# A change to a kernel

A Trainium2 kernel in Tile. Each change is traced through the code before it is run; then its result is given, and at the end why.

## The inputs

From the reference program:

~~~python
D_MODEL = 1024
BATCH = 1
SEQ = 512
DEPTH = 1
CHUNK = 64
N_MEM = 256
EPS = 1e-6
NEG_INF = -1e30
N_NORMS = 6
BRANCH_DIM = D_MODEL // 2
N_BRANCH = 3
HEAD_DIM = 64
A_Q_HEADS = BRANCH_DIM // HEAD_DIM
A_KV_HEADS = 2
A_GROUP = A_Q_HEADS // A_KV_HEADS
A_Q_DIM = A_Q_HEADS * HEAD_DIM
A_KV_DIM = A_KV_HEADS * HEAD_DIM
WINDOW = 128
WINDOW_CHUNKS = WINDOW // CHUNK
ATT_BLOCK = 128
SGU_CHUNK = 128
SGU_GROUPS = 4
SGU_DIM = BRANCH_DIM
SGU_GROUP_DIM = SGU_DIM // SGU_GROUPS
POOL_WINDOWS = (2, 4, 8, 16)
POOL_GROUPS = 4
POOL_DIM = BRANCH_DIM
POOL_GROUP_DIM = POOL_DIM // POOL_GROUPS
IN_SIZES = (A_Q_DIM, A_KV_DIM, A_KV_DIM, SGU_DIM, SGU_DIM, POOL_DIM, N_BRANCH * D_MODEL)
IN_DIM = A_Q_DIM + 2 * A_KV_DIM + 2 * SGU_DIM + POOL_DIM + N_BRANCH * D_MODEL
MEM_HEADS = 4
MEM_HEAD_DIM = 128
MEM_DIM = MEM_HEADS * MEM_HEAD_DIM
D_FF = 4 * D_MODEL
kernel_name = "hybrid_gated_parallel_streaming_trunk"
_drawn_inputs = setup_inputs
def setup_inputs(seed: int = 0) -> dict:
    key = jax.random.key(seed)
    ks = jax.random.split(key, 20)
    f32 = jnp.float32
    def dense(k, shape, fan_in):
        return jax.random.normal(k, shape, f32) * (fan_in ** -0.5)
    return {
        "x": jax.random.normal(ks[0], (BATCH, SEQ, D_MODEL), f32),
        "mem": jax.random.normal(ks[1], (BATCH, N_MEM, D_MODEL), f32),
        "g_norm": 1.0 + 0.1 * jax.random.normal(ks[2], (DEPTH, N_NORMS, D_MODEL), f32),
        "g_mem": 1.0 + 0.1 * jax.random.normal(ks[3], (DEPTH, D_MODEL), f32),
        "w_in": dense(ks[4], (DEPTH, D_MODEL, IN_DIM), D_MODEL),
        "attn_sinks": 0.5 * jax.random.normal(ks[5], (DEPTH, A_Q_HEADS), f32),
        "w_spatial": dense(ks[6], (DEPTH, SGU_GROUPS, SGU_CHUNK, SGU_CHUNK), SGU_CHUNK),
        "b_spatial": 1.0 + 0.1 * jax.random.normal(ks[7], (DEPTH, SGU_GROUPS, SGU_CHUNK), f32),
        "g_sgu": 1.0 + 0.1 * jax.random.normal(ks[8], (DEPTH, SGU_DIM), f32),
        "w_pool": dense(ks[9], (DEPTH, POOL_GROUPS, POOL_GROUP_DIM, POOL_GROUP_DIM), POOL_GROUP_DIM),
        "pool_scale": 1.0 + 0.1 * jax.random.normal(ks[10], (DEPTH, POOL_DIM), f32),
        "w_branch": dense(ks[11], (DEPTH, N_BRANCH, BRANCH_DIM, D_MODEL), BRANCH_DIM),
        "w_out": dense(ks[12], (DEPTH, D_MODEL, D_MODEL), D_MODEL),
        "w_q_mem": dense(ks[13], (DEPTH, D_MODEL, MEM_DIM), D_MODEL),
        "w_kv_mem": dense(ks[14], (DEPTH, D_MODEL, 2 * MEM_DIM), D_MODEL),
        "w_o_mem": dense(ks[15], (DEPTH, MEM_DIM, D_MODEL), MEM_DIM),
        "w_up": dense(ks[16], (DEPTH, D_MODEL, D_FF), D_MODEL),
        "w_down": dense(ks[17], (DEPTH, D_FF, D_MODEL), D_FF),
    }
def setup_inputs(seed=0):
    import zlib
    import numpy as np
    out = dict(_drawn_inputs(seed))
    spreads = {}
    factors = {'attn_sinks': 23.983}
    for name, (base, spread) in spreads.items():
        noise = np.random.default_rng([zlib.crc32(name.encode()), seed]).standard_normal(out[name].shape)
        drawn = base * np.exp(spread * noise) if base else spread * noise
        out[name] = __import__('jax').numpy.asarray(drawn.astype(out[name].dtype))
    for name, factor in factors.items():
        out[name] = (out[name] * factor).astype(out[name].dtype)
    return out
~~~

## The kernel

This version passes the check below. Parts that the changes do not touch are left out, as marked.

~~~python
import math
from contextlib import ExitStack
import numpy as np
import concourse.bass as bass
import concourse.tile as tile
from concourse import mybir
from concourse._compat import with_exitstack
F32 = mybir.dt.float32
F32R = mybir.dt.float32r
AF = mybir.ActivationFunctionType
ALU = mybir.AluOpType
AX = mybir.AxisListType
P = 128
D = 1024
S = 512
NT = S // P
KD = D // P
HALF = 256
M = 256
EPS = 1e-6
NEG = -8e30
NSLOT, NHALF, NBIG = 29, 9, 8
NRING = 6
WARM = 10
LAG = 2
FILL0 = 2
AHEAD = 4
UPK, UP0 = 4, 5
NPAIR = (2, 4, 4, 4)
FIRST = (0, 4, 12, 20, 28)
T_Q = 0
T_K = T_Q + 4
T_V = T_K + 1
T_SV = T_V + 1
T_SU = T_SV + 4
T_PC = T_SU + 4
T_GATE = T_PC + 4
T_BR = T_GATE + 24
T_OUT = T_BR + 12
T_QM = T_OUT + 8
T_KM = T_QM + 4
T_VM = T_KM + 4
T_OM = T_VM + 4
T_UP = T_OM + 4
T_DN = T_UP + 32
START = (T_K, T_V, T_Q)
N_W = T_DN + 32
C_ID, C_MA, C_M0, C_RC = 0, 128, 384, 640
C_N = 672
V_G, V_GM, V_PS = 0, 48, 56
V_N = 60
@with_exitstack
def trunk(ctx: ExitStack, tc: tile.TileContext, xT, xt0, memT, wst, cst, vec, rows, wsp, wpl, out):
    nc = tc.nc
    tn = ctx.enter_context(tc.tile_pool(name="tn", bufs=1))
    per = ctx.enter_context(tc.tile_pool(name="per", bufs=1))
    wp = ctx.enter_context(tc.tile_pool(name="wp", bufs=1))
    sl = ctx.enter_context(tc.tile_pool(name="sl", bufs=1))
    cp = ctx.enter_context(ExitStack())
    pp = cp.enter_context(tc.tile_pool(name="pp", bufs=8, space=bass.MemoryType.PSUM))
    cs = per.tile([P, C_N], F32, name="cs")
    vc = per.tile([P, 64], F32, name="vc")[:, :V_N]
    ident = cs[:, C_ID:C_ID + P]
    ones = tn.tile([P, 1], F32, name="ones")
    mhalf = tn.tile([P, 4], F32, name="mhalf")
    def slot(name, dt=F32, shape=None):
        return sl.tile(shape or [P, S], dt, name=name, tag="slot", bufs=NSLOT)
    late, extra = [], []
    def half(name):
        return late[1].tile([P, HALF], F32, name=name, tag="half", bufs=NHALF)
    def tiny(name, bufs=3):
        return tn.tile([P, 4], F32, name=name, tag=name, bufs=bufs)
    def pair(name, shape=None):
        return slot(name + "h", F32R, shape), slot(name + "l", F32R, shape)
    def pair_of(pool, name):
        return tuple(pool.tile([P, S], F32R, name=name + z, tag="act", bufs=2 * KD) for z in "hl")
    def bank(name="ps"):
        return pp.tile([P, 512], F32, name=name, tag="ps")
    keep = tc.keep_in_program_order
    def mm(*args, **kw):
        keep(nc.tensor.matmul(*args, **kw))
    def turn(o, i):
        keep(nc.tensor.transpose(o, i, ident))
    wdma = {}
    nparts = [0]
    def parts_of(name, shape=None):
        nparts[0] += 1
        more = nparts[0] % (NRING + len(extra))
        pool, n = (extra[more], 1) if more < len(extra) else (wp, NRING)
        return tuple(pool.tile(shape or [P, 1024], F32R, name=f"w{c}{name}", tag=f"w{c}", bufs=n) for c in ("hi", "lo"))
    nraw = [0]
    def wraw(i):
        nraw[0] += 1
        pool = late[0] if len(extra) > 1 and nraw[0] % 2 else wp
        return pool.tile([P, 1024], F32, name=f"wraw{i}", tag="wraw", bufs=2)
    def wtiles(i):
        return wraw(i), *parts_of(i)
    def wtile(i, fence=()):
        raw, hi, lo = wtiles(i)
        wdma[i] = nc.sync.dma_start(raw, wst[i]).ins
        with ExitStack() as c:
            for ins in fence:
                c.enter_context(tc.issue_after(ins))
            split(hi, lo, raw)
        return hi, lo
    def after(i, dst, src):
        with tc.issue_after(wdma[i]):
            nc.sync.dma_start(dst, src)
    def free(ins):
        return ins
    def split(hi, lo, src, order=free):
        return (order(nc.scalar.copy(hi, src)).ins,
                order(nc.vector.tensor_tensor(lo, src, hi.bitcast(F32), op=ALU.subtract)).ins)
    def split_scaled(hi, lo, src, g, order=free):
        order(nc.scalar.activation(hi, src, AF.Identity, scale=g))
        order(nc.vector.scalar_tensor_tensor(lo, src, g, hi.bitcast(F32), op0=ALU.mult, op1=ALU.subtract))
    def mm3(o, a, b, first, last):
        mm(o, lhsT=a[0], rhs=b[0], start=first, stop=False)
        mm(o, lhsT=a[0], rhs=b[1], start=False, stop=False)
        mm(o, lhsT=a[1], rhs=b[0], start=False, stop=last)
    def blk(w, j, n=P):
        return tuple(z[:, j * n:(j + 1) * n] for z in w)
    def cut(act, lo, hi):
        return tuple(z[:, lo:hi] for z in act)
    def halfcut(hf):
        return hf * HALF, (hf + 1) * HALF
    def gemm(w, act, j0, nk, ps, lo=0, hi=S):
        for k in range(nk):
            mm3(ps, blk(w, j0 + k), cut(act[k], lo, hi), k == 0, k == nk - 1)
    def sqacc(sacc, src, first, n, eng=None, order=free):
        if first:
            order(nc.scalar.activation(sacc, src, AF.Square))
        else:
            sq = half("sq") if n == HALF else slot("sq")
            order(nc.scalar.activation(sq, src, AF.Square))
            order((eng or nc.vector).tensor_tensor(sacc, sacc, sq, op=ALU.add))
    class Rstd:
        def __init__(self, sacc, n, dim=D):
            self.t = n // P
            ps = bank()
            for i in range(self.t):
                mm(ps[:, i:i + 1], lhsT=sacc[:, i * P:(i + 1) * P], rhs=ones, start=True, stop=True)
            ms, self.rs = tiny("ms"), tiny("rs", 4)
            nc.vector.tensor_scalar(ms[:, :self.t], ps[:, :self.t], 1.0 / dim, EPS, op0=ALU.mult, op1=ALU.add)
            nc.gpsimd.tensor_tensor(self.rs[:, :self.t], ms[:, :self.t], mhalf[:, :self.t], op=ALU.pow)
        def spread(self):
            ps = bank()
            for i in range(self.t):
                mm(ps[:, i * P:(i + 1) * P], lhsT=self.rs[:, i:i + 1].broadcast_to([P, P]), rhs=ident,
                   start=True, stop=True)
            return ps[:, :self.t * P]
        def copied(self):
            n = self.t * P
            t = half("rb") if n == HALF else slot("rb")
            self.end = nc.vector.tensor_copy(t, self.spread()).ins
            return t
    with ExitStack() as c1:
        a = c1.enter_context(tc.tile_pool(name="a", bufs=1))
        def whole(name, dt=F32, shape=None):
            return a.tile(shape or [P, 4, HALF], dt, name=name, tag="s", bufs=8)
        rows2 = [a.tile([P, 2, S], F32, name=f"xr{i}", tag="wq", bufs=4) for i in range(4)]
# ... lines 162 to 170 left out
        sink = tn.tile([P, 8], F32, name="sink")
# ... lines 172 to 196 left out
        def block(i, w=None, fence=()):
            ps = bank()
            gemm(w or wtile(i, fence), xg, 0, KD, ps)
            return ps
        def scaled(ps, name):
            t = slot(name)
            nc.vector.tensor_tensor(t, ps, rb0, op=ALU.mult)
            return t
# ... lines 205 to 213 left out
        def slot1(name, dt=F32, shape=None):
            return a.tile(shape or [P, S], dt, name=name, tag="slot1", bufs=4)
# ... lines 216 to 224 left out
        def quad(name, dt=F32R):
            return a.tile([P, 4, S], dt, name=name, tag="y", bufs=4)
        yah, yal = quad("yah"), quad("yal")
        nsink = tn.tile([P, 8], F32, name="nsink")
# ... lines 229 to 233 left out
        def products(n):
            ks = max(n - 1, 0) * P
            ps = {(h, bp): bank() for bp in range(2) for h in range(2)}
            for b in range(4):
                for x, y, z in ((0, 0, 0), (0, 1, 1), (1, 0, 2)):
                    for h in range(2):
                        r = slice(h * 64, (h + 1) * 64)
                        mm(ps[h, b // 2][:, b % 2 * 256:(b % 2 + 1) * 256], lhsT=q[b][x][r, n * P:(n + 1) * P],
                           rhs=kk[y][r, ks:ks + 256], start=z == 0, stop=z == 2)
            for h in range(2):
                raws[2 * n + h] = [ps[h, bp] for bp in range(2)]
        def scores(i):
# ... lines 246 to 255 left out
            sk = sink[:, 4 * h:4 * h + 4]
            nc.vector.scalar_tensor_tensor(ng, mx, -0.125, nsink[:, 4 * h:4 * h + 4], op0=ALU.mult, op1=ALU.min)
            maxed[i] = nc.vector.tensor_tensor(es, sk, ng, op=ALU.add).ins
            for b in range(4):
                z = prob[i][:, b, :]
                nc.scalar.activation(z, z, AF.Exp, bias=ng[:, b:b + 1], scale=0.125, accum_out=den[:, b:b + 1])
            exps.append(nc.scalar.activation(es, es, AF.Exp).ins)
            stats[i] = es, den, rd
        def normalised(i):
            es, den, rd = stats[i]
            nc.vector.tensor_tensor(den, den, es, op=ALU.add)
            nc.vector.reciprocal(rd, den)
            for b in range(4):
                z = prob[i][:, b, :]
                nc.scalar.activation(z, z, AF.Identity, scale=rd[:, b:b + 1])
        def turned(i):
            n, h = units[i]
            ptr[i] = tuple(whole(f"t{i}{z}", F32R, [P, 2, S]) for z in "hl")
            for kb in range(2 if n else 1):
                pt = bank()
                for b in range(4):
                    turn(pt[:, b * P:(b + 1) * P], prob[i][:, b, kb * P:(kb + 1) * P])
                ends[i] = split(*(z[:, kb, :] for z in ptr[i]), pt)
        def mixed(i):
            n, h = units[i]
            r = slice(h * 64, (h + 1) * 64)
            ks = max(n - 1, 0)
            po = bank()
            nb = 2 if n else 1
            for kb in range(nb):
                mm3(po, (vh[:, ks + kb, :], vl[:, ks + kb, :]), tuple(z[:, kb, :] for z in ptr[i]), kb == 0, kb == nb - 1)
            po4 = po[r].rearrange("p (b i) -> p b i", b=4)
            split(yah[r, :, n * P:(n + 1) * P], yal[r, :, n * P:(n + 1) * P], po4)
        def fence(j):
            i = j - FILL0 - AHEAD
            if i >= 0:
                return exps[min(i, len(exps) - 1)], maxed[min(i, len(exps) - 1)]
            return qend if j > 1 else (r0.end,)
        ssv = tn.tile([P, NT], F32, name="ssv")
        vn, wsv = [], []
        def vgate(t):
            if not wsv:
                wsv.extend(wtile(T_SV + i, fence(8 + i)) for i in range(4))
            ps = bank()
            for k in range(KD):
                mm3(ps, cut(xg[k], t * P, (t + 1) * P), blk(wsv[k // 2], k % 2, 512), k == 0, k == KD - 1)
            vn.append(ps)
        def vgelu(t):
            gv = slot1(f"gv{t}")
            nc.scalar.activation(gv, vn[t], AF.Gelu_apprx_tanh, scale=r0.rs[:, t:t + 1])
            nc.scalar.activation(slot("sq"), gv, AF.Square, accum_out=ssv[:, t:t + 1])
            vn[t] = gv
        c, u = quad("c", F32), quad("u", F32)
        def into(z, g, i, j):
            nc.vector.tensor_tensor(z[:, g, :], block(i, None, fence(j)), rb0, op=ALU.mult)
# ... lines 311 to 323 left out
        fill = [lambda g=g: into(c, g, T_PC + g, g) for g in range(4)] + [
            lambda g=g: into(u, g, T_SU + g, 4 + g) for g in range(4)] + [lambda t=t: vgate(t) for t in range(NT)]
        for i in range(len(units) + LAG):
            if i == 0:
                for _ in range(FILL0):
                    fill.pop(0)()
            if i < len(units):
                if i % 2 == 0:
                    products(i // 2)
                scores(i)
            if 1 <= i <= len(units):
                normalised(i - 1)
            if i >= LAG:
# ... lines 337 to 365 left out
        def sub(o, p, q):
            nc.vector.tensor_tensor(o, p, q, op=ALU.subtract)
        def add(o, p, q):
            nc.vector.tensor_tensor(o, p, q, op=ALU.add)
        def mul(o, p, q):
            nc.vector.tensor_tensor(o, p, q, op=ALU.mult)
        def each(y):
            return [tuple(z[:, b, :] for z in y) for b in range(4)]
        ys = {0: each((yah, yal))}
        ncr = tn.tile([P, NT], F32, name="nrs")
        nc.vector.tensor_scalar_mul(ncr, r0.rs, -1.0)
        xs = {i: tuple(whole(f"x{i}{z}", F32R) for z in "hl") for i in (5, 7, 6, 3)}
        def quarters(j):
            lo, hi = rows2[j], rows2[2 + j]
            with tc.issue_after(exps[-1]):
                for i in range(2):
                    for r, k in ((lo, 2 * j + i), (hi, 4 + 2 * j + i)):
                        nc.scalar.activation(r[:, i, :], r[:, i, :], AF.Identity, scale=vc[:, V_G + k:V_G + k + 1])
            a0, a1, b0, b1 = lo[:, :, :HALF], lo[:, :, HALF:], hi[:, :, :HALF], hi[:, :, HALF:]
            def cast(i, src, sign=None):
                h, l = (z[:, 2 * j:2 * j + 2, :] for z in xs[i])
                if sign:
                    split_scaled(h, l, src, sign)
                else:
                    split(h, l, src)
# ... lines 391 to 397 left out
            cast(3, b0)
        def block_of(i, j, tb):
            t = slice(tb * P, (tb + 1) * P)
            if i in xs:
                return tuple(z[:, j, t] for z in xs[i])
            hf, k = {1: (0, j), 2: (0, 4 + j), 4: (1, 4 + j)}[i]
            return tuple(z[:, hf * HALF + tb * P:hf * HALF + (tb + 1) * P] for z in xg[k])
        wq, sg, acc, pss = {}, {}, {}, {}
        def quarter(n, ab, of="wq"):
            got = []
            for pp in range(2):
                t = (a.tile([P, 1024], F32, name=f"wq{ab}", tag="wq", bufs=4) if of == "wq" else wraw(f"q{ab}"))
                nc.sync.dma_start(t, wst[T_GATE + 8 * n + 2 * ab + pp])
                got.append(t)
            return got
        def gathered(n):
            wq[0], wq[1] = quarter(n, 0), quarter(n, 1)
        def plus(q, n, ab):
            for pp in range(2):
                nc.gpsimd.dma_start(q[pp], wst[T_GATE + 8 * n + 2 * ab + pp], accum_op=ALU.add)
        def gready(n, i):
# ... lines 419 to 441 left out
            if i == 5:
                plus(wq[0], n, 3)
                plus(wq[1], n, 3)
            if i == 4 and n < 2:
                gathered(n + 1)
            return ws
        GROUP = {1: "y", 6: "y", 7: "y", 4: "y", 5: "z", 3: "z", 2: "x"}
        AT = {1: (0, 0), 2: (0, 0), 6: (0, 1), 3: (0, 1), 7: (1, 1), 4: (1, 0)}
        def gproduct(n, i, ws):
            for tb in range(2):
                g = GROUP[i]
                if i in (1, 5, 2):
                    pss[g, tb] = bank()
                ps = pss[g, tb]
                for j in range(4):
                    x1, w1 = block_of(i, j, tb), cut(ws[j // 2], j % 2 * 512, j % 2 * 512 + 512)
                    for z, (p1, q1) in enumerate(((0, 0), (0, 1), (1, 0))):
                        mm(ps, lhsT=x1[p1], rhs=w1[q1], start=i in (1, 5, 2) and j == 0 and z == 0,
                           stop=j == 3 and z == 2, skip_group_check=i not in (1, 5, 2))
                if i == 5:
                    continue
                hf, cc = AT[i]
                t = 2 * hf + tb
                if i in (1, 6, 7, 4):
                    sg[t, cc] = (slot1 if cc == hf else slot)(f"g{t}{cc}")
                z = sg[t, cc]
                if i in (1, 6, 7):
                    nc.scalar.copy(z, ps)
                if i == 2:
                    add(z, z, ps)
                if i == 7:
                    add(z, z, pss["z", tb])
                if i == 3:
                    add(z, z, ps)
                if i in (2, 3, 4, 7):
                    nc.scalar.activation(z, ps if i == 4 else z, AF.Sigmoid, scale=(ncr if cc else r0.rs)[:, t:t + 1])
                    if n == 0:
                        mul(acc[t, cc], acc[t, cc], z)
        def bunit(n, cc, t, ws):
            ps = bank()
            for b in range(4):
                mm3(ps, cut(ys[n][b], t * P, (t + 1) * P), cut(ws[b // 2], b % 2 * 512, b % 2 * 512 + 512), b == 0, b == 3)
            if n == 0:
                acc[t, cc] = slot(f"acc{t}{cc}")
                nc.scalar.copy(acc[t, cc], ps)
            else:
                z = sg[t, cc]
                mul(z, z, ps)
                add(acc[t, cc], acc[t, cc], z)
        def bready(n, cc):
            return [wtile(T_BR + 4 * n + 2 * cc + p) for p in range(2)]
        def spatial():
            yb = quad("ybh"), quad("ybl")
            ys[1] = each(yb)
            for g in range(4):
                ps = bank()
                for n in range(NT):
                    mm(ps[:, n * P:(n + 1) * P], lhsT=vn[n][:, g * P:(g + 1) * P], rhs=wsT[:, g, :], start=True, stop=True)
                t = slot(f"sp{g}")
                nc.vector.tensor_tensor(t.rearrange("p (n i) -> p n i", n=NT), ps.rearrange("p (n i) -> p n i", n=NT),
                                        bsp[:, g:g + 1, :].broadcast_to([P, NT, P]), op=ALU.add)
                mul(t, t, u[:, g, :])
                split(*ys[1][g], t)
        def pooled():
            ps = [bank() for _ in range(4)]
            for g in range(4):
                mm(ps[g], lhsT=wpool[:, g, :], rhs=c[:, g, :], start=True, stop=True)
            yc = quad("ych"), quad("ycl")
            ys[2] = each(yc)
            for g in range(4):
                split_scaled(*ys[2][g], ps[g], vc[:, V_PS + g:V_PS + g + 1])
        mg = []
        def merged(hf):
            if not mg:
                mg.extend(pair(f"mg{k}") for k in range(KD))
            for k in range(0, KD, 2):
                pt = bank()
                for kk2 in range(2):
                    for tb in range(2):
                        turn(pt[:, kk2 * HALF + tb * P:kk2 * HALF + (tb + 1) * P],
                             acc[2 * hf + tb, k // 4][:, (k % 4 + kk2) * P:(k % 4 + kk2 + 1) * P])
                for kk2 in range(2):
                    nc.scalar.copy(cut(mg[k + kk2], *halfcut(hf))[0], pt[:, kk2 * HALF:(kk2 + 1) * HALF])
                for kk2 in range(2):
                    hi, lo = cut(mg[k + kk2], *halfcut(hf))
                    end = nc.vector.tensor_tensor(lo, pt[:, kk2 * HALF:(kk2 + 1) * HALF], hi.bitcast(F32),
                                                  op=ALU.subtract).ins
            return end
        G = [1, 5, 2, 6, 7, 4, 3]
        steps = [("B", 0, 0), ("B", 0, 1), ("S",), ("P",)] + [("G", 0, i) for i in G] + [("G", 1, i) for i in G] + [
            ("B", 1, 0), ("B", 1, 1)] + [("G", 2, i) for i in G] + [("E", 0), ("E", 1)]
        got = {}
        def prepare(st):
            if st == ("B", 0, 1):
                quarters(0)
                for t in range(NT):
                    nc.vector.scalar_tensor_tensor(vn[t], vn[t], rsv[:, t:t + 1], gsg, op0=ALU.mult, op1=ALU.mult)
            if st == ("S",):
                quarters(1)
                gathered(0)
            if st[0] == "B":
                return bready(*st[1:])
            if st[0] == "G":
                return gready(*st[1:])
            if st[0] == "E":
                return bready(2, st[1])
        for n in range(-2, len(steps)):
            if n + 2 < len(steps):
                got[n + 2] = prepare(steps[n + 2])
            if n < 0:
                continue
            st = steps[n]
            if st[0] == "B":
                for t in range(NT):
                    bunit(*st[1:], t, got[n])
            if st[0] == "S":
                spatial()
            if st[0] == "P":
                pooled()
            if st[0] == "G":
                gproduct(*st[1:], got[n])
        e = got[len(steps) - 2], got[len(steps) - 1]
        for t in range(NT):
            for cc in range(2):
                bunit(2, cc, t, e[cc])
                if (t, cc) == (2, 0):
                    merged(0)
    late.append(ctx.enter_context(tc.tile_pool(name="late", bufs=1)))
    extra.append(late[0])
    x, xend = {}, {}
    def gvec(i, k):
        return vc[:, V_G + i * KD + k:V_G + i * KD + k + 1]
    def rstd(ss, name):
        ms, rs = tiny("ms")[:, 0:1], tiny(name, NT)[:, 0:1]
        nc.vector.scalar_tensor_tensor(ms, ss[:, 0:1], EPS, ss[:, 1:2], op0=ALU.add, op1=ALU.add)
        nc.gpsimd.tensor_tensor(rs, ms, mhalf[:, 0:1], op=ALU.pow)
        return rs
    def squares(ss, c, src):
        nc.scalar.activation(slot("sq"), src, AF.Square, scale=1.0 / 32, accum_out=ss[:, c:c + 1])
    def residual(t, ss, yg):
        rs = rstd(ss, "ry")
        for c in range(2):
            xend[t] = nc.vector.scalar_tensor_tensor(x[t][c], yg[c], rs, x[t][c], op0=ALU.mult, op1=ALU.add).ins
    def factor(t):
        ss = tiny("sx")
        for c in range(2):
            squares(ss, c, x[t][c])
        return rstd(ss, "rx")
    def by_channel(hf, dst, gi):
        for k in range(0, KD, 2):
            pt = bank()
            for j in range(2):
                for tb in range(2):
                    turn(pt[:, j * HALF + tb * P:j * HALF + (tb + 1) * P],
                         x[2 * hf + tb][k // 4][:, (k % 4 + j) * P:(k % 4 + j + 1) * P])
            for j in range(2):
                nc.scalar.activation(cut(dst[k + j], *halfcut(hf))[0], pt[:, j * HALF:(j + 1) * HALF], AF.Identity,
                                     scale=gvec(gi, k + j))
            for j in range(2):
                hi, lo = cut(dst[k + j], *halfcut(hf))
                nc.vector.scalar_tensor_tensor(lo, pt[:, j * HALF:(j + 1) * HALF], gvec(gi, k + j), hi.bitcast(F32),
                                               op0=ALU.mult, op1=ALU.subtract)
    with ExitStack() as c2:
        m = c2.enter_context(tc.tile_pool(name="m", bufs=1))
        late.append(m)
        def big(name, dt=F32, shape=None):
            return m.tile(shape or [P, 4, HALF], dt, name=name, tag="big", bufs=NBIG)
        ssm = half("ssm")
        mh = [(big(f"mh{i}", F32R), big(f"ml{i}", F32R)) for i in range(2)]
        mx = [tuple(z[:, k % 4, :] for z in mh[k // 4]) for k in range(KD)]
        mt = {}
        def fetched(k):
            mt[k] = half(f"mt{k}")
            nc.gpsimd.dma_start(mt[k], memT[k * P:(k + 1) * P, :])
        def memory(k):
            if k + 4 < KD:
                fetched(k + 4)
            split_scaled(*mx[k], mt[k], vc[:, V_GM + k:V_GM + k + 1])
            sqacc(ssm, mt[k], k == 0, M, nc.gpsimd)
        for k in range(4):
            fetched(k)
        def grow(name, at):
            g = big(name, F32, [P, 1024])
            nc.gpsimd.dma_start(g, rows[0:1, at:at + 1024].broadcast_to([P, 1024]))
            return g
        g1, ygs, sss = grow("g1", 2056), {}, {}
        wout = {}
        yg0 = [big(f"yg{i}", F32, [P, 2, S]) for i in range(2)]
        def projected(c, t):
            ps = bank()
            for k in range(KD):
                mm3(ps, cut(mg[k], t * P, (t + 1) * P), blk(wout[c, k // 2], k % 2, 512), k == 0, k == KD - 1)
            if c == 0:
                sss[t] = tiny("sy", NT)
            squares(sss[t], c, ps)
            ygs[t, c] = slot("yg") if c else yg0[t // 2][:, t % 2, :]
            mul(ygs[t, c], ps, g1[:, c * 512:(c + 1) * 512])
            if c:
                residual(t, sss[t], (ygs[t, 0], ygs[t, 1]))
# ... lines 641 to 664 left out
        def keys(h):
            ps = bank()
            gemm(wtile(T_KM + h), mx, 0, KD, ps[:, :M], 0, M)
            t = half("kt")
            nc.vector.tensor_tensor(t, ps[:, :M], rbm, op=ALU.mult)
            kend.append(split(*(z[:, h % 2, :] for z in km[h // 2]), t))
# ... lines 671 to 677 left out
        rsc = [tn.tile([P, NT], F32, name=f"rsc{i}") for i in range(2)]
# ... lines 679 to 682 left out
        def act(name, shape=None, dt=F32R):
            return m.tile(shape or [P, S], dt, name=name, tag="act", bufs=2 * KD)
        def queries(*hs):
            w, ps = [wtile(T_QM + h) for h in hs], [bank() for h in hs]
            for k in range(KD):
                for z, p in zip(w, ps):
                    mm3(p, blk(z, k), xm[k], k == 0, k == KD - 1)
            for h, p in zip(hs, ps):
                qm[h] = pair(f"qm{h}")
                qend[h] = split(*qm[h], p)
        def mscores(h):
# ... lines 694 to 697 left out
            for i in range(2):
# ... lines 699 to 703 left out
                for j in range(2):
                    nc.scalar.activation(s[:, j, :], ps[:, j, :], AF.Exp, bias=ng[:, j:j + 1],
                                         scale=rsc[0][:, 2 * i + j:2 * i + j + 1], accum_out=den[:, j:j + 1])
                nc.vector.reciprocal(rd, den)
                mul(s, s, rd.unsqueeze(2).broadcast_to([P, 2, M]))
        def values(t):
            if not wvm:
                wvm.extend(wtile(T_VM + i, ()) for i in range(4))
            ps = bank()
            for k in range(KD):
                mm3(ps, cut(mx[k], t * P, (t + 1) * P), blk(wvm[k // 2], k % 2, 512), k == 0, k == KD - 1)
            vm[t] = pair(f"vm{t}")
            split_scaled(*vm[t], ps, rm.rs[:, t:t + 1])
        def mturned(h):
            for kb in range(2):
                pt = bank()
                for t in range(NT):
                    turn(pt[:, t * P:(t + 1) * P], sx[h][t // 2][:, t % 2, kb * P:(kb + 1) * P])
                ptm[h, kb] = (act(f"p{h}{kb}h"), act(f"p{h}{kb}l")) if h < 2 else pair(f"p{h}{kb}")
                split(*ptm[h, kb], pt)
        def mmixed(h):
            po = bank()
            for kb in range(2):
                mm3(po, cut(vm[kb], h * P, (h + 1) * P), ptm[h, kb], kb == 0, kb == 1)
            om[h] = act(f"om{h}h"), act(f"om{h}l")
            oend[h] = split(*om[h], po)
# ... lines 730 to 773 left out
    with ExitStack() as c3:
        f = c3.enter_context(tc.tile_pool(name="f", bufs=1))
        dr = c3.enter_context(tc.tile_pool(name="dr", bufs=1, space=bass.MemoryType.DRAM))
        rel = {}
        def sub(o, p, q):
            nc.vector.tensor_tensor(o, p, q, op=ALU.subtract)
        def add(o, p, q):
            nc.vector.tensor_tensor(o, p, q, op=ALU.add)
        def relu2(ps, i, lo, hi):
            r, j = divmod(i, 4)
            if r not in rel:
                rel[r] = f.tile([P, 4, S], F32, name=f"r{r}", tag="r", bufs=2)
            z = rel[r][:, j, lo:hi]
            nc.scalar.activation(z, ps[:, :hi - lo], AF.Relu)
            nc.scalar.activation(z, z, AF.Square)
        def whole(name):
            return f.tile([P, 1024], F32, name=name, tag="q", bufs=4)
        qs = {}
        def tiles_of(g, ab):
            n = NPAIR[g] // 2
            at = T_DN + FIRST[g] + (2 * ab[0] + ab[1]) * n
            return range(at, at + n)
        def loads(g, *quarters):
            for ab in quarters:
                qs[g, ab] = []
                for pp, i in enumerate(tiles_of(g, ab)):
                    q = wraw(f"q{ab}") if ab[0] else whole(f"q{ab[0]}{ab[1]}")
                    qs[g, ab].append(q)
                    wdma[i] = nc.sync.dma_start(q, wst[i]).ins
                    if ab == (0, 1):
                        nc.gpsimd.dma_start(q, wst[tiles_of(g, (1, 1))[pp]], accum_op=ALU.add)
# ... lines 805 to 822 left out
        xd = dr.tile([S, D], F32, name="xd")
# ... lines 824 to 826 left out
        rq, rq32 = (tn.tile([P, NT], F32, name=z) for z in ("rq", "rq32"))
        for t in range(NT):
            rx = factor(t)
            nc.vector.tensor_tensor(rq[:, t:t + 1], rx, rx, op=ALU.mult)
        nc.vector.tensor_scalar_mul(rq32, rq, 1.0 / 32)
        cp.close()
        p3 = c3.enter_context(tc.tile_pool(name="p3", bufs=1, space=bass.MemoryType.PSUM))
        def held(name):
            return p3.tile([P, 512], F32, name=name, tag=name)
        def up(i, w):
            ps = held("t0")
            gemm(w, xf, 0, KD, ps)
            relu2(ps, i, 0, S)
        xs = {5: [cut(xf[j], HALF, S) for j in range(4)]}
        def quarters():
            def joined(hf, c, t):
                for j in range(4):
                    h, l = cut(xf[4 * c + j], *halfcut(hf))
                    add(t[:, j, :], h.bitcast(F32), l.bitcast(F32))
                return t
            def room(name, tag, bufs):
                return f.tile([P, 4, HALF], F32, name=name, tag=tag, bufs=bufs)
            def new(i):
                h, l = (f.tile([P, 4, HALF], F32R, name=f"xs{i}{z}", tag="xs", bufs=6) for z in "hl")
                xs[i] = [(h[:, j, :], l[:, j, :]) for j in range(4)]
                return h, l
            a21, a22 = joined(1, 0, room("x21", "s", 2)), joined(1, 1, room("x22", "q", 4))
            sub(a22, a22, a21)
            a11 = joined(0, 0, room("x11", "q", 4))
            sub(a21, a11, a21)
            split(*new(7), a21)
            for j in range(4):
                split(*xs[5][j], a22[:, j, :])
            add(a11, a11, a22)
            split_scaled(*new(6), a11, -1.0)
            for j in range(4):
                for part in cut(xf[4 + j], *halfcut(0)):
                    sub(a11[:, j, :], a11[:, j, :], part.bitcast(F32))
            split(*new(3), a11)
        def two_ready(i):
            w0, w1 = (wraw(T_UP + i + j) for j in range(2))
            for j, w in enumerate((w0, w1)):
                nc.sync.dma_start(w, wst[T_UP + i + j])
            l, r = slice(0, 512), slice(512, 1024)
            got = {}
            def cast(src, *ps):
                for n, p in enumerate(ps):
                    got[p] = cut(part, 512 * (p in (2, 6, 3)), 512 * (p in (2, 6, 3)) + 512)
                at = 512 * (ps[0] == 6)
                split(*(cut(part, at, at + src.shape[-1])), src)
            part = parts_of("u1")
            cast(w0, 1, 2)
            add(w0[:, l], w0[:, l], w1[:, l])
            part = parts_of("u5")
            cast(w0[:, l], 5)
            add(w1[:, l], w1[:, l], w1[:, r])
            add(w0[:, l], w0[:, l], w1[:, r])
            cast(w0[:, l], 6)
            part = parts_of("u7")
            cast(w1, 7, 3)
            add(w0[:, r], w0[:, l], w0[:, r])
            part = parts_of("u4")
            cast(w0[:, r], 4)
            return got
        def two(i, ws):
            r, j = divmod(i, 4)
            if r not in rel:
                rel[r] = f.tile([P, 4, S], F32, name=f"r{r}", tag="r", bufs=2)
            z = rel[r]
            c11, c12, c21, c22 = (z[:, j + c, h * HALF:(h + 1) * HALF] for h in range(2) for c in range(2))
            xa = {1: [cut(xf[k], 0, HALF) for k in range(4)], 2: [cut(xf[4 + k], 0, HALF) for k in range(4)],
                  4: [cut(xf[4 + k], HALF, S) for k in range(4)], **xs}
            y, x2, z5 = (held(n)[:, :HALF] for n in ("v0", "t1", "v1"))
            def one(p, ps):
                first = p in (1, 2, 5)
                for k in range(4):
                    w1, a1 = blk(ws[p], k), xa[p][k]
                    for n, (q1, q2) in enumerate(((0, 0), (0, 1), (1, 0))):
                        mm(ps, lhsT=w1[q1], rhs=a1[q2], start=first and k == 0 and n == 0, stop=k == 3 and n == 2,
                           skip_group_check=not first)
            one(1, y)
            nc.scalar.copy(c11, y)
            one(2, x2)
            add(c11, c11, x2)
            nc.scalar.activation(c11, c11, AF.Relu)
            one(5, z5)
            nc.scalar.copy(c22, z5)
            one(6, y)
            nc.scalar.copy(c12, y)
            one(3, z5)
            add(c12, c12, z5)
            one(7, y)
            add(c22, c22, y)
            def rest():
                one(4, y)
                nc.scalar.activation(c21, y, AF.Relu)
                nc.scalar.activation(z[:, j, :], z[:, j, :], AF.Square)
                nc.scalar.activation(z[:, j + 1, :], z[:, j + 1, :], AF.Relu, scale=-1.0)
                nc.scalar.activation(z[:, j + 1, :], z[:, j + 1, :], AF.Square)
            return rest
        acc, sums = {}, {}
        def halves(g, a):
            n = NPAIR[g]
            r, j = divmod(FIRST[g] + a * n, 4)
            return rel[r][:, j:j + n, :HALF], rel[r][:, j:j + n, HALF:]
        def parts(g, src, name):
            act = tuple(z[:, :NPAIR[g], :] for z in parts_of(f"a{name}", [P, 4, HALF]))
            if name == 6:
                split_scaled(*act, src, -1.0)
            else:
                split(*act, src)
            return act
        def ready(g, i):
            def new(name):
                sums[g, name] = f.tile([P, 4, HALF], F32, name=name, tag="s", bufs=2)[:, :NPAIR[g], :]
                return sums[g, name]
            def plus(ab, of):
                for q, i in zip(qs[g, ab], tiles_of(g, of)):
                    nc.gpsimd.dma_start(q, wst[i], accum_op=ALU.add)
            a0, a1 = halves(g, 0)
            if i == 1:
                first, second = a0, (0, 0)
            if i == 7:
                first, second = new("s3"), (0, 1)
                sub(first, a0, a1)
            if i > 1 and i != 7:
                b0, b1 = halves(g, 1)
            if i == 5:
                first, second = new("s1"), (0, 0)
                sub(first, b1, a1)
            if i == 6:
                first, second = sums[g, "s1"], (0, 0)
            if i == 4:
                first, second = b1, (0, 0)
            if i == 3:
                first, second = sums[g, "s1"], (1, 1)
                sub(first, first, b0)
            if i == 2:
                first, second = b0, (1, 0)
            if i in (2, 3):
                loads(g, second)
            act, ws = parts(g, first, i), []
            if i == 5:
                add(first, first, a0)
            for q in qs[g, second]:
                w = parts_of(f"b{i}")
                split(*w, q)
                ws.append(w)
            if i in (1, 5, 6):
                plus((0, 0), {1: (0, 1), 5: (1, 1), 6: (1, 0)}[i])
            return act, ws
        BANKS = {1: "y", 7: "y", 6: "y", 4: "y", 5: "z", 3: "z", 2: "y"}
        ADDED = {1: ((0, 0, 1), (0, 1, -1)), 7: ((0, 1, 1),), 6: ((0, 1, -1), (1, 1, -1)), 4: ((1, 0, 1),),
                 5: ((1, 1, -1),), 3: ((0, 1, -1),), 2: ((0, 0, 1),)}
        banks = {}
        def product(g, i, act, ws, between=None):
            for tb in range(2):
                if tb and between:
                    between()
                name = BANKS[i] + str(tb)
                new = i in (1, 5, 2)
                if new:
                    banks[name] = held(name)
                ps = banks[name]
                for j in range(NPAIR[g]):
                    w1, w2 = tuple(z[:, j, tb * P:(tb + 1) * P] for z in act), cut(ws[j // 2], j % 2 * 512, j % 2 * 512 + 512)
                    for n, (q1, q2) in enumerate(((0, 0), (0, 1), (1, 0))):
                        mm(ps, lhsT=w1[q1], rhs=w2[q2], start=new and j == 0 and n == 0,
                           stop=j == NPAIR[g] - 1 and n == 2, skip_group_check=not new)
                for hf, c, sign in ADDED[i]:
                    if (hf, c, tb) not in acc:
                        acc[hf, c, tb] = slot(f"c{hf}{c}{tb}")
                        nc.scalar.activation(acc[hf, c, tb], ps, AF.Identity, scale=float(sign))
                    else:
                        (add if sign > 0 else sub)(acc[hf, c, tb], acc[hf, c, tb], ps)
        xt, gy, eh = {}, [], []
        def down(act, ws):
            finish = None
            for t in range(NT):
                hf, tb = divmod(t, 2)
                got, last = [], t == NT - 1
                order = keep if t >= NT - 2 else free
                for lo, hi in ((0, 512), (512, 896), (896, 1024)) if last else ((0, 512), (512, 1024)):
                    n, c = hi - lo, lo // 512
                    ps = held(("v0", "v1", "y0", "y1", "z0", "z1", "t0", "t1", "v0")[2 * t + len(got)])[:, :n]
                    for j in range(4):
                        mm3(ps, cut(act[j], t * P, (t + 1) * P), cut(ws[j], lo, hi), j == 0, j == 3)
                    yv = acc[hf, c, tb][:, lo - 512 * c:hi - 512 * c]
                    if hi == D:
                        gain(got[0], order)
                    order(nc.vector.tensor_tensor(yv, yv, ps, op=ALU.add))
                    s2 = tiny("s2")[:, 0:1]
                    nc.scalar.activation(slot("sq")[:, :n], yv, AF.Square, scale=rq32[:, t:t + 1], accum_out=s2)
                    got.append((lo, hi, yv, slot("yg")[:, :n], s2))
                    if finish and lo == 0:
                        finish()
                finish = ended(t, got, order)
            finish()
        def gain(part, order):
            lo, hi, yv, yg, _ = part
            c = lo // 512
            order(nc.vector.tensor_tensor(yg, yv, gy[c][:, lo - 512 * c:hi - 512 * c], op=ALU.mult))
        def ended(t, got, order):
            rs, rr, ms = tiny("rst", 2)[:, 0:1], tiny("rr", 2)[:, 0:1], tiny("m2")[:, 0:1]
            order(nc.vector.scalar_tensor_tensor(ms, got[0][4], EPS, got[1][4], op0=ALU.add, op1=ALU.add))
            gain(got[1], order)
            if len(got) > 2:
                m2, ms = ms, tiny("m2")[:, 0:1]
                order(nc.vector.tensor_tensor(ms, got[2][4], m2, op=ALU.add))
            nc.gpsimd.tensor_tensor(rs, ms, mhalf[:, 0:1], op=ALU.pow)
            if len(got) > 2:
                gain(got[2], order)
            def finish():
                order(nc.vector.tensor_tensor(rr, rs, rq[:, t:t + 1], op=ALU.mult))
                for lo, hi, yv, yg, _ in got:
                    order(nc.vector.scalar_tensor_tensor(yv, yg, rr, xt[t][:, lo:hi], op0=ALU.mult, op1=ALU.add))
                    if hi % 512 == 0:
                        hf, tb = divmod(t, 2)
                        nc.sync.dma_start(out[t * P:(t + 1) * P, hi - 512:hi], acc[hf, hi // 512 - 1, tb])
            return finish
        steps = [("M", 0, 1), ("U", 5), ("M", 0, 5), ("M", 0, 7), ("M", 0, 6), ("V", 6), ("M", 0, 4), ("M", 0, 3), ("M", 0, 2)]
        for g in range(1, 4):
            u = FIRST[g] + 4
            steps += [("V", u), ("M", g, 1), ("V", u + 2), ("M", g, 7), ("V", u + 4), ("M", g, 5), ("M", g, 6), ("V", u + 6),
                      ("M", g, 4), ("M", g, 3), ("M", g, 2)]
        steps += [("D",)]
        def prepare(st):
            if st[0] == "U":
                return wtile(T_UP + st[1])
            if st[0] == "V":
                return two_ready(st[1])
            if st[0] == "D":
                gy.extend(slot(f"gy{c}") for c in range(2))
                for c in range(2):
                    nc.sync.dma_start(gy[c], rows[0:1, 1032 + c * 512:1032 + (c + 1) * 512].broadcast_to([P, 512]))
                ws = [wtile(T_DN + FIRST[4] + j) for j in range(4)]
                for t in range(NT):
                    xt[t] = whole(f"xt{t}")
                    nc.sync.dma_start(xt[t], xd[t * P:(t + 1) * P, :])
                return ws
            if st[0] == "M":
                g, i = st[1:]
                got = ready(g, i)
                if i == 4 and g < 3:
                    loads(g + 1, (0, 0), (0, 1))
                return got
        got, rest = {}, None
        for n in range(2):
            got[n] = prepare(steps[n])
        for n, st in enumerate(steps):
            if st[0] == "U":
                up(st[1], got.pop(n))
                quarters()
            elif st[0] == "V":
                rest = two(st[1], got.pop(n))
            elif st[0] == "M":
                product(st[1], st[2], *got.pop(n), rest)
                if rest and steps[n - 1][1] >= FIRST[4]:
                    for j in range(2):
                        i = steps[n - 1][1] + j
                        eh.append(pair(f"e{i}"))
                        split(*eh[-1], rel[7][:, i - FIRST[4], :])
                rest = None
            else:
                down(eh, got.pop(n))
            if n + 2 < len(steps):
                got[n + 2] = prepare(steps[n + 2])
def _stationary(w, cols):
    k = w.shape[0] // P
    return [np.ascontiguousarray(w[:, c].reshape(k, P, P).transpose(1, 0, 2)).reshape(P, k * P) for c in cols]
def _stream(w_in, w_branch, w_out, w_q_mem, w_kv_mem, w_o_mem, w_up, w_down):
    r = np.arange
    blocks = lambda o, n: [r(o + i * P, o + (i + 1) * P) for i in range(n)]
    heads = [np.concatenate([r(b * 64, b * 64 + 64), r((4 + b) * 64, (4 + b) * 64 + 64)]) for b in range(4)]
    moving = lambda w: [np.ascontiguousarray(w[2 * i * P:2 * (i + 1) * P].reshape(2, P, 512).transpose(1, 0, 2))
                        .reshape(P, 1024) for i in range(4)]
    two = lambda w, k, c: np.concatenate([w[(k + j) * P:(k + j + 1) * P, c * 512:(c + 1) * 512] for j in range(2)], axis=1)
    t = _stationary(w_in, heads + blocks(512, 2))
    t += moving(w_in[:, 1280:1792])
    t += _stationary(w_in, blocks(768, 4))
    t += _stationary(w_in, blocks(1792, 4))
    for n in range(3):
        w = w_in[:, 2304 + n * D:2304 + (n + 1) * D]
        t += [two(w, 4 * a + 2 * p, c) for a in range(2) for c in range(2) for p in range(2)]
    for n in range(3):
        wb = w_branch[n]
        if n == 0:
            wb = wb[np.concatenate(heads)]
        t += [two(wb, 2 * p, c) for c in range(2) for p in range(2)]
    t += [two(w_out, 2 * p, c) for c in range(2) for p in range(4)]
    t += _stationary(w_q_mem, blocks(0, 4))
    t += _stationary(w_kv_mem, blocks(0, 4))
    t += moving(w_kv_mem[:, 512:])
    t += [two(w_o_mem, 2 * p, c) for c in range(2) for p in range(2)]
    t += _stationary(w_up, blocks(0, 32))
    t += [two(w_down, FIRST[g] + NPAIR[g] * a + 2 * p, c) for g in range(4) for a in range(2) for c in range(2)
          for p in range(NPAIR[g] // 2)]
    t += [w_down[i * P:(i + 1) * P] for i in range(FIRST[4], 32)]
    return np.stack(t)
def _constants():
    c = np.zeros((P, C_N), np.float32)
    c[:, C_ID:C_ID + P] = np.eye(P)
    q = np.arange(P)[:, None] // 64
    k = np.arange(256)[None, :] // 64
    c[:, C_MA:C_MA + 256] = np.where((k <= q + 2) & (k >= q), 0.0, NEG)
    c[:, C_M0:C_M0 + 256] = np.where(k <= q, 0.0, NEG)
    c[:, C_RC:C_RC + 16] = 1.0 / (np.arange(16) + 1.0)
    return c
def kernel(**inputs):
    import concourse.bacc as bacc
    from concourse.bass_utils import run_bass_kernel_spmd
    v = {k: np.asarray(a) for k, a in inputs.items()}
    cols = lambda a: a.reshape(-1, P).T
    w = {k: v[k][0] for k in ("w_in", "w_branch", "w_out", "w_q_mem", "w_kv_mem", "w_o_mem", "w_up", "w_down")}
    arrays = {
        "xT": np.ascontiguousarray(v["x"][0].T),
        "xt0": np.ascontiguousarray(v["x"][0]),
        "memT": np.ascontiguousarray(v["mem"][0].T),
        "wst": _stream(**w),
        "cst": _constants(),
        "vec": np.ascontiguousarray(np.concatenate(
            [cols(v["g_norm"][0]), cols(v["g_mem"][0]), cols(v["pool_scale"][0])], axis=1)),
        "rows": np.concatenate([v["attn_sinks"][0], v["b_spatial"][0].reshape(-1), v["g_sgu"][0],
                                v["g_norm"][0, 5], v["g_norm"][0, 1], v["g_norm"][0, 3]])[None, :],
        "wsp": np.ascontiguousarray(v["w_spatial"][0].transpose(2, 0, 1)),
        "wpl": np.ascontiguousarray(v["w_pool"][0].transpose(1, 0, 2)),
    }
    nc = bacc.Bacc("TRN2", target_bir_lowering=False, num_devices=1)
    args = [nc.dram_tensor(k, a.shape, mybir.dt.from_np(a.dtype), kind="ExternalInput").ap()
            for k, a in arrays.items()]
    args.append(nc.dram_tensor("out", (S, D), F32, kind="ExternalOutput").ap())
    with tile.TileContext(nc) as tc:
        trunk(tc, *args)
    r = run_bass_kernel_spmd(nc, [arrays], core_ids=[0])
    return r.results[0]["out"][None]
~~~

## The check

Each version is built for the chip and then run in the instruction-level simulator with its race detector on. The run must end, and the outputs must be finite and agree with the reference within bounds. A version can fail by a data race, a semaphore race, a deadlock, NaN or inf, wrong values, a read of memory that it has not written, or a refusal by the build. The simulator fills memory that was never written with NaN and refuses most reads of bytes that still belong to an earlier tile. Tile gives a tile its slot at its first write; tiles of one tag take their slots in the order in which the code first writes them, while other ready work may be reordered; a deadlock over slots is found when the kernel is built.

## Change 1, to the kernel above

~~~diff
--- before.py
+++ after.py
@@ -909,6 +909,7 @@
             one(2, x2)
             add(c11, c11, x2)
             nc.scalar.activation(c11, c11, AF.Relu)
+            nc.scalar.activation(c11, c11, AF.Square)
             one(5, z5)
             nc.scalar.copy(c22, z5)
             one(6, y)
@@ -917,12 +918,12 @@
             add(c12, c12, z5)
             one(7, y)
             add(c22, c22, y)
+            nc.scalar.activation(z[:, j + 1, :], z[:, j + 1, :], AF.Relu, scale=-1.0)
+            nc.scalar.activation(z[:, j + 1, :], z[:, j + 1, :], AF.Square)
             def rest():
                 one(4, y)
                 nc.scalar.activation(c21, y, AF.Relu)
-                nc.scalar.activation(z[:, j, :], z[:, j, :], AF.Square)
-                nc.scalar.activation(z[:, j + 1, :], z[:, j + 1, :], AF.Relu, scale=-1.0)
-                nc.scalar.activation(z[:, j + 1, :], z[:, j + 1, :], AF.Square)
+                nc.scalar.activation(c21, c21, AF.Square)
             return rest
         acc, sums = {}, {}
         def halves(g, a):
@@ -981,14 +982,14 @@
         banks = {}
         def product(g, i, act, ws, between=None):
             for tb in range(2):
-                if tb and between:
-                    between()
                 name = BANKS[i] + str(tb)
                 new = i in (1, 5, 2)
                 if new:
                     banks[name] = held(name)
                 ps = banks[name]
                 for j in range(NPAIR[g]):
+                    if between and not tb and j == NPAIR[g] // 2:
+                        between()
                     w1, w2 = tuple(z[:, j, tb * P:(tb + 1) * P] for z in act), cut(ws[j // 2], j % 2 * 512, j % 2 * 512 + 512)
                     for n, (q1, q2) in enumerate(((0, 0), (0, 1), (1, 0))):
                         mm(ps, lhsT=w1[q1], rhs=w2[q2], start=new and j == 0 and n == 0,
@@ -1047,7 +1048,7 @@
         steps = [("M", 0, 1), ("U", 5), ("M", 0, 5), ("M", 0, 7), ("M", 0, 6), ("V", 6), ("M", 0, 4), ("M", 0, 3), ("M", 0, 2)]
         for g in range(1, 4):
             u = FIRST[g] + 4
-            steps += [("V", u), ("M", g, 1), ("V", u + 2), ("M", g, 7), ("V", u + 4), ("M", g, 5), ("M", g, 6), ("V", u + 6),
+            steps += [("V", u), ("M", g, 1), ("V", u + 2), ("M", g, 7), ("M", g, 5), ("V", u + 4), ("M", g, 6), ("V", u + 6),
                       ("M", g, 4), ("M", g, 3), ("M", g, 2)]
         steps += [("D",)]
         def prepare(st):
@@ -1089,8 +1090,9 @@
                 rest = None
             else:
                 down(eh, got.pop(n))
-            if n + 2 < len(steps):
-                got[n + 2] = prepare(steps[n + 2])
+            for i in range(n + 1, min(n + 3, len(steps))):
+                if i not in got and (i == n + 1 or steps[i][0] != "M" or steps[i][1] == 0 or steps[i][2] != 5):
+                    got[i] = prepare(steps[i])
 def _stationary(w, cols):
     k = w.shape[0] // P
     return [np.ascontiguousarray(w[:, c].reshape(k, P, P).transpose(1, 0, 2)).reshape(P, k * P) for c in cols]
~~~

### Trace

1. The hunks in order.
 - `two`, first: adds `Square` on `c11`, half of one `rel` row, on ScalarE.
 - `two`, second: `Relu`/`Square` of row `z[:, j + 1, :]` move out of `rest`, which now squares only `c21`.
 - `product`: `between()` moves from the start of `tb == 1` into `tb == 0`, at `j == NPAIR[g] // 2`. This touches the PE order between bank `v0` and banks `y0`/`z0`.
 - `steps`: for groups 1 to 3, `("M", g, 5)` now precedes `("V", u + 4)`.
 - Driver: preparation covers steps n+1 and n+2, and an `("M", g, 5)` with g > 0 is held back to n+1. This touches the order of `parts_of`, `wraw`, `r` and `s` tiles.

2. Row halves in `two`. The generator runs h outer and c inner. So `c11` is `z[:, j, :256]`, `c12` is `z[:, j+1, :256]`, `c21` is `z[:, j, 256:]` and `c22` is `z[:, j+1, 256:]`. Is every element still rectified and squared exactly once?
 - `c11`: copy of product 1, plus product 2, Relu, then the new Square. The old Square over all of `z[:, j, :]` is gone, so there is one square.
 - `c21`: Relu from `y` in `rest`, then its own Square. One.
 - Row j+1: Relu with scale -1.0, then Square, both moved whole. One each.
 The values are unchanged.

3. Is row j+1 final when the moved Relu reads it? `c12` is last changed by `add(c12, c12, z5)` after `one(3, z5)`. `c22` is last changed by `add(c22, c22, y)` after `one(7, y)`. Both lines come before the moved pair, and product 4 feeds only `c21`. The ScalarE read after a VectorE add, and the in-place Square after Relu, are ordinary tile accesses that get Tile's waits. The operands are fp32 SBUF to SBUF, legal on ScalarE.

4. `rest` and bank `v0`. `one(4, y)` adds to `y` with start False, after products 1, 6 and 7. Its write must follow the VectorE read in `add(c22, c22, y)`. That read is traced earlier on the same tile, so the dependency stands. No other `held("v0")` appears before the next `two`, so the has_written bits there stay set.

5. `rest` now runs while the product's group in `y0` is open. Can a start flag of one clear the other's bits? The Trainium skill's PSUM page says `first_mm` clears only the bank that holds the output. `v0` and `y0` are different tags in a pool where each tile is one whole bank ([P, 512] fp32 = 2 KiB), and `one(4, y)` passes `start=first and ...` with `first` False. The group check already meets two groups open at once in `products`, where `mm(ps[h, b // 2]...)` alternates two banks with no skip flag. Nothing breaks in PSUM.

6. How often does `between` run? `if between and not tb and j == NPAIR[g] // 2`: for g = 0, NPAIR is 2, so j = 1; otherwise 4, so j = 2. It is reached once per product, with tb = 0. `mm` goes through `keep`, so PE order is this program order.

7. The driver by hand. Indices 0 to 8 are group 0. Group 1 starts at 9: V8 (9), M1 (10), V10 (11), M7 (12), M5 (13), V12 (14), M6 (15), V14 (16), M4 (17), M3 (18), M2 (19).
 - n = 0: index 1 is present; index 2 is `("M", 0, 5)` and the test `steps[i][1] == 0` lets it through, as in the old driver.
 - n = 11: index 12 present; index 13 held back.
 - n = 12: index 13 prepared, then index 14.
 - n = 13: 14 present; 15 prepared.
 - Last: `("D",)` passes by `!= "M"` at two steps before the end; `min(n + 3, len(steps))` bounds the range.
 `got.pop(n)` therefore always finds its key, and short-circuiting keeps `steps[i][2]` off the two-field tuples.

8. Does `ready(1, 5)` read finished data? It does `sub(first, b1, a1)` with b1 = `rel[2][:, 0:4, 256:]`. V8 writes columns 0 and 1, V10 columns 2 and 3. V8's `rest` is inside M1 (10), V10's inside M7 (12). Preparation of M5 comes after step 12, so all four `c21` writes are traced first. Preparation two steps ahead would have come after step 11, before V10's `c21`; the hold-back condition closes exactly that. Groups 2 and 3 have the same spacing, with `rel[4]` and `rel[6]`.

9. `rel` slots, tag `r`, bufs 2. `rel[3]` is first written in V12 (14) and takes `rel[1]`'s slot. The last reads of `rel[1]` are `sub(first, b1, a1)` and `add(first, first, a0)` in `ready(1, 5)`, traced after step 12. M6, M4, M3 and M2 call `halves(g, 0)` but only slice. `rel[4]` is written at the next V, after `ready(1, 2)` read b0 of `rel[2]`. No cycle.

10. The `parts_of` ring. V takes 4 pairs, M with NPAIR 4 takes 1 + 2 = 3. The new allocation order M7, M5, V12, M6, V14 equals the consumption order. Could the late piece `u4` block a ring? Preparing V14 after V12 finds `u4` of V12, M6's three and its own four, 8; V8, M1, V10 gave the same 8 before. In any case `u4` is released by `rest` in M6, whose needs (`u4` and M6's pieces) were allocated earlier, so a writer waiting for a slot waits only for earlier products.

11. Other tags. `wraw` order remains the four Vs, then `loads` in M3 and M2; M5 takes none. `s` order stays `s3`, then `s1`. The M order is still 1, 7, 5, 6, 4, 3, 2, so the `plus` accumulations on `qs[g, (0, 0)]` and bank reuse of `y`/`z` are unchanged.

12. `eh`: in group 3, V28 is now followed by M6 and V30 by M4. `rest` is set there, `steps[n - 1][1]` is 28 and 30, and the splits of `rel[7]` follow the product containing `rest`, so they read squared rows. Order 28 to 31 holds for `down`. After M7, `rest = None`, so M5 gets no stale closure.

13. No fault was found. The riskiest access is `sub(first, b1, a1)` in M5, now prepared one step before use; `i == n + 1 or ...` places it after V's `rest`. The expected cost is at most a PE stall. The forecast is that the version passes.

Verdict before the run: it passes the check (chance of passing: 92 in 100).

### Result

The version passed the check.

## Why change 1 passed

A near version read memory that it had not written, or went out of bounds:

~~~text
RuntimeError: Attempt to read data for sbuf tensor r2_5091 (id: 841) accessed memory that's potentially conflicting with
  - r0_4383 (line 786, id: 733)
~~~

From that version to this one:

~~~diff
--- before.py
+++ after.py
@@ -547,7 +547,6 @@
                 return bready(2, st[1])
         for n in range(-2, len(steps)):
-            for i in range(n + 1, min(n + 3, len(steps))):
-                if i not in got and (i == n + 1 or steps[i][0] != "M" or steps[i][1] == 0 or steps[i][2] != 5):
-                    got[i] = prepare(steps[i])
+            if n + 2 < len(steps):
+                got[n + 2] = prepare(steps[n + 2])
             if n < 0:
                 continue
@@ -1092,6 +1091,7 @@
             else:
                 down(eh, got.pop(n))
-            if n + 2 < len(steps):
-                got[n + 2] = prepare(steps[n + 2])
+            for i in range(n + 1, min(n + 3, len(steps))):
+                if i not in got and (i == n + 1 or steps[i][0] != "M" or steps[i][1] == 0 or steps[i][2] != 5):
+                    got[i] = prepare(steps[i])
 def _stationary(w, cols):
     k = w.shape[0] // P
~~~

The easiest place to break was `sub(first, b1, a1)` in `ready(1, 5)`. Its `b1` is `rel[2][:, 0:4, 256:]`, and column 2 of that half is V10's `c21`, written only in `rest`. V10 is step 11. Its `rest` runs inside M7, step 12, and M5 is step 13. The line `if i not in got and (i == n + 1 or ...)` keeps M5 from being prepared after step 11, so it is prepared after step 12, when `c21` has been traced.

The near version had `got[n + 2] = prepare(steps[n + 2])` in that driver, with the same step list. It had the hold-back loop in the earlier driver instead, where no `r` tile exists yet. M5 was then prepared after step 11 and read that half of column 2 before any write to it. Tag `r` has `bufs=2`, so `r2` takes the slot of `r0`, and those bytes still belonged to `r0`. The message names exactly `r2` against `r0`. It does not name the reading instruction, but in code order this `sub` is the only read of those bytes of `r2` that comes before their write. The deciding rule comes from the stated check: most reads of bytes that still belong to an earlier tile are refused, as this one was. The read must be traced after the write.

On a chip. No chip run of this version is shown, and a pass in the simulator leaves that open.

The trace in hindsight. The forecast was right, and step 8 decided it. It named preparation after step 11, before V10's `c21`, as the danger and the hold-back as what closes it; the near version's message shows that danger. The recount agrees: M7 is 12, M5 is 13, `FIRST[1]` + 4 = 8 gives `rel[2]`, and V10 fills columns 2 and 3. 

The pass settles, in the simulator, the doubt over the open `y0` group beside `v0`, and, when the kernel is built, the doubt over the ring in step 10. That ring argument leaned partly on left-out lines, since the printed lines do not show everything that goes into `extra`.

To carry over. When a change reorders steps in a driver that prepares work ahead, check for each early preparation that every delayed write it reads, here `c21` in `rest`, has already been traced, and that the hold-back stands in that same driver.
